# A change to a kernel

A Trainium2 kernel in Tile. Each change is traced through the code before it is run; then its result is given, and at the end why.

## The inputs

From the reference program:

~~~python
D_MODEL = 2048
BATCH = 1
SEQ = 512
DEPTH = 2
MEM_TOKENS = 256
EPS = 1e-6
ROPE_THETA = 10000.0
Q_BLOCK = 128
MLA_HEADS = D_MODEL // 256
QK_NOPE_DIM = 128
QK_ROPE_DIM = 64
QK_HEAD_DIM = QK_NOPE_DIM + QK_ROPE_DIM
V_HEAD_DIM = 128
Q_LORA_RANK = D_MODEL // 4
KV_LORA_RANK = D_MODEL // 8
MLA_WIDTH = MLA_HEADS * V_HEAD_DIM
CONV_WIDTH = D_MODEL // 4
CONV_K = 3
MEM_HEADS = 4
MEM_HEAD_DIM = D_MODEL // 16
MEM_WIDTH = MEM_HEADS * MEM_HEAD_DIM
MIX_WIDTH = MLA_WIDTH + CONV_WIDTH + MEM_WIDTH
IN_SPLITS = (Q_LORA_RANK, KV_LORA_RANK, QK_ROPE_DIM, CONV_WIDTH, CONV_WIDTH, CONV_WIDTH, MEM_WIDTH, MIX_WIDTH)
IN_COLS = Q_LORA_RANK + KV_LORA_RANK + QK_ROPE_DIM + 3 * CONV_WIDTH + MEM_WIDTH + MIX_WIDTH
kernel_name = "hybrid_mla_shortconv_memory_encoder"
_drawn_inputs = setup_inputs
def setup_inputs(seed: int = 0) -> dict:
    key = jax.random.key(seed)
    ks = jax.random.split(key, 16)
    f32 = jnp.float32
    def w(k, shape, fan_in):
        return jax.random.normal(k, shape, f32) * (fan_in ** -0.5)
    def gain(k, shape):
        return 1.0 + 0.02 * jax.random.normal(k, shape, f32)
    x = jax.random.normal(ks[0], (BATCH, SEQ, D_MODEL), f32)
    mem = jax.random.normal(ks[1], (BATCH, MEM_TOKENS, D_MODEL), f32)
    offset = jax.random.randint(ks[2], (BATCH, 1), 0, 4096, dtype=jnp.int32)
    positions = (offset + jnp.arange(SEQ, dtype=jnp.int32)[None, :]).astype(jnp.int32)
    return {
        "x": x,
        "mem": mem,
        "positions": positions,
        "pre_norm_g": gain(ks[3], (DEPTH, D_MODEL)),
        "w_in": w(ks[4], (DEPTH, D_MODEL, IN_COLS), D_MODEL),
        "q_norm_g": gain(ks[5], (DEPTH, Q_LORA_RANK)),
        "w_uq": w(ks[6], (DEPTH, Q_LORA_RANK, MLA_HEADS * QK_HEAD_DIM), Q_LORA_RANK),
        "kv_norm_g": gain(ks[7], (DEPTH, KV_LORA_RANK)),
        "w_ukv": w(ks[8], (DEPTH, KV_LORA_RANK, MLA_HEADS * (QK_NOPE_DIM + V_HEAD_DIM)), KV_LORA_RANK),
        "conv_w": w(ks[9], (DEPTH, CONV_K, CONV_WIDTH), CONV_K),
        "mem_norm_g": gain(ks[10], (DEPTH, D_MODEL)),
        "w_mk": w(ks[11], (DEPTH, D_MODEL, MEM_WIDTH), D_MODEL),
        "w_mv": w(ks[12], (DEPTH, D_MODEL, MEM_WIDTH), D_MODEL),
        "w_o": w(ks[13], (DEPTH, MIX_WIDTH, D_MODEL), MIX_WIDTH),
        "post_norm_g": gain(ks[14], (DEPTH, D_MODEL)),
    }
def setup_inputs(seed=0):
    import zlib
    import numpy as np
    out = dict(_drawn_inputs(seed))
    spreads = {}
    factors = {'q_norm_g': 8.0, 'kv_norm_g': 8.0, 'mem_norm_g': 8.0}
    for name, (base, spread) in spreads.items():
        noise = np.random.default_rng([zlib.crc32(name.encode()), seed]).standard_normal(out[name].shape)
        drawn = base * np.exp(spread * noise) if base else spread * noise
        out[name] = __import__('jax').numpy.asarray(drawn.astype(out[name].dtype))
    for name, factor in factors.items():
        out[name] = (out[name] * factor).astype(out[name].dtype)
    return out
~~~

## The kernel

This version passes the check below. Parts that the changes do not touch are left out, as marked.

~~~python
import concourse.bass as bass
import concourse.tile as tile
from concourse import mybir
from concourse.masks import make_identity
F32 = mybir.dt.float32
F32R = mybir.dt.float32r
I32 = mybir.dt.int32
AF = mybir.ActivationFunctionType
ALU = mybir.AluOpType
AX = mybir.AxisListType
P = 128
D = 2048
S = 512
KT = D // P
NT = S // P
MT = 256
HEADS = 8
NOPE = 128
ROPE = 64
HALF = ROPE // 2
QR_ = 512
KVR = 256
EPS = 1e-6
O_Q, O_KV, O_PE = 0, 512, 768
O_GB, O_GC, O_XI, O_QM, O_G = 832, 1344, 1856, 2368, 2880
# ... lines 26 to 34 left out
def inv_two_pi_parts(n, bits=12):
# ... lines 36 to 38 left out
    parts = []
    for _ in range(n):
        e = 0
        while rest * Fraction(2) ** e < 2 ** (bits - 1):
            e += 1
        m = int(rest * Fraction(2) ** e)
        part = Fraction(m) / Fraction(2) ** e
        parts.append(float(part))
        rest -= part
    return parts
MAGIC = 1.5 * 2.0 ** 23
TWO_PI = 6.283185307179586
# ... lines 51 to 58 stand in the diff
        self.sums, self.then = sums, then
        self.place = place
# ... lines 61 to 67 stand in the diff
        self.pools = raw, hi, lo
        self.ahead, self.loads_ahead, self.more_ahead = ahead, loads_ahead, more_ahead
        self.steps = []
        self.early = 0
        self.queue = []
    def begin_loads(self, n):
        def f():
            self.early = n
            self.load(n)
        return f
    def begin_prep(self, n):
        return lambda: self.prep(n)
    def add(self, fn, units=(), room=0.0, ahead=None):
        self.steps.append((list(units), fn, room, self.ahead if ahead is None else ahead))
    def defer(self, cost, fn):
        self.queue.append((cost, fn))
    def until(self, there):
        while not there():
            self.queue.pop(0)[1]()
    def settle(self):
        while self.queue:
            self.queue.pop(0)[1]()
    def run(self):
        nc = self.nc
        raw, hip, lop = self.pools
        seq = [u for us, *_ in self.steps for u in us]
        tiles, outs = {}, {}
        at = {"load": 0, "prep": 0}
        users = {}
        for c, u in enumerate(seq):
            users.setdefault(u.key, []).append(c)
        after = {a: b for cs in users.values() for a, b in zip(cs, cs[1:])}
        first_more = [c for c, u in enumerate(seq) if u.more is not None and users[u.key][0] == c]
        def move(engine, t, off, src, **kw):
# ... lines 102 to 104 left out
            dst = t[:, off:off + n]
            if len(src.shape) == 3:
                dst = dst.rearrange("p (a b) -> p a b", b=src.shape[2])
            engine.dma_start(dst, src, **kw)
            return off + n
        def load(upto):
            upto = max(upto, self.early)
            while at["load"] < min(upto, len(seq)):
                u = seq[at["load"]]
                for key, srcs in u.loads.items():
                    t = u.place() if u.place else raw.tile([P, 1024], F32, tag="raw", name=f"wr{len(tiles)}")
                    off = 0
                    for src in srcs:
                        off = move(nc.sync, t, off, src)
                    tiles[key] = t[:, :off]
                at["load"] += 1
        def more(c):
            u = seq[c]
            move(nc.gpsimd, tiles[u.key], 0, u.more, accum_op=ALU.add)
        self.load = load
        def prep(upto):
            while at["prep"] < min(upto, len(seq)):
                c = at["prep"]
                load(c + 1)
                while first_more and first_more[0] <= c + self.more_ahead:
                    load(first_more[0] + 1)
                    more(first_more.pop(0))
                u = seq[c]
                src = tiles[u.key]
                for a, b in u.sums:
# ... lines 135 to 137 left out
                if u.alloc is None:
                    hi = hip.tile([P, 1024], F32R, tag="wh", name=f"wh{c}")
                    lo = lop.tile([P, 1024], F32R, tag="wl", name=f"wl{c}")
                else:
                    hi, lo = u.alloc()
                if u.gain is None:
                    for k in range(u.parts):
                        h = slice(k * n // u.parts, (k + 1) * n // u.parts)
                        nc.scalar.copy(hi[:, h], src[:, h])
                        nc.vector.tensor_tensor(lo[:, h], src[:, h], hi[:, h].bitcast(F32), op=ALU.subtract)
                else:
                    gains = u.gain()
                    for k, g in enumerate(gains):
                        h = slice(k * (n // len(gains)), (k + 1) * (n // len(gains)))
# ... lines 152 to 159 stand in the diff
                if c in after and seq[after[c]].more is not None:
                    more(after[c])
        self.prep = prep
        c = 0
        spare = 0.0
        for units, fn, room, ahead in self.steps:
            n = len(units)
            if n:
                load(c + n + self.ahead + self.loads_ahead)
                prep(c + n + ahead)
            fn(*[outs.pop(c + i) for i in range(n)])
            c += n
            spare = min(spare + room, 2.5)
            while self.queue and spare >= self.queue[0][0]:
                cost, put_off = self.queue.pop(0)
                spare -= cost
                put_off()
def encoder(tc, x, xt, mem, memt, positions, columns, w_in, q_norm_g, w_uq, kv_norm_g, w_ukv,
# ... lines 178 to 180 left out
    depth = w_in.shape[0]
    es = ExitStack()
    def pool(name, bufs=1, **kw):
# ... lines 184 to 186 left out
    raw_p = pool("raw", bufs=RAW, reuse_waits="tile")
# ... lines 188 to 192 left out
    dram = pool("dram", space=bass.MemoryType.DRAM)
    pr = Program(nc, raw_p, hi_p, lo_p)
    add = pr.add
    G = {}
# ... lines 197 to 200 left out
    def bank(name="ps", dt=F32):
        return banks.tile([P, 512], dt, tag="bank", name=nm(name))
    def slab(name, dt=F32):
        return slabs.tile([P, D], dt, tag="slab", name=nm(name))
    def scrap(name, w=512, dt=F32):
        return piece.tile([P, 512], dt, tag="piece", name=nm(name))[:, :w]
    def small(w=1, tag="st"):
        return stat.tile([P, w], F32, tag=tag, name=nm(tag))
    def mm3(ps, a, b, first, last, **kw):
        (ah, al), (bh, bl) = a, b
        nc.tensor.matmul(ps, ah, bh, start=first, stop=False, **kw)
        nc.tensor.matmul(ps, ah, bl, start=False, stop=False, **kw)
        nc.tensor.matmul(ps, al, bh, start=False, stop=last, **kw)
    def split_to(hi, lo, src):
        nc.scalar.copy(hi, src)
        nc.vector.tensor_tensor(lo, src, hi.bitcast(F32), op=ALU.subtract)
    def rsqrt_mean(ssq, n, w=1, more=EPS, on=None):
        ms = small(w, "ms")
        (on or nc.gpsimd).tensor_scalar(ms, ssq, 1.0 / n, more, op0=ALU.mult, op1=ALU.add)
        r = small(w, "r")
        nc.gpsimd.tensor_tensor(r, ms, G["mhalf"][:, :w], op=ALU.pow)
# ... lines 222 to 224 left out
    def setup():
        onesr = scrap("ones", P, F32R)
# ... lines 227 to 233 left out
        mhalf = const.tile([P, 4], F32, name="mhalf")
        nc.gpsimd.memset(mhalf, -0.5)
        G.update(ident=identr.bitcast(F32), identr=identr, mhalf=mhalf, junk=const.tile([P, 512], mybir.dt.bfloat16, name="junk"))
# ... lines 237 to 249 left out
    def tables():
# ... lines 251 to 272 left out
        def wave(shift):
            def g():
                q, f, tot, c = (v["scr"][:, i, :] for i in (2, 3, 4, 5))
                name = "cos2" if shift else "sin2"
                dst = G[name] = const.tile([P, NT, 2, HALF], F32, name=name)
# ... lines 278 to 294 left out
        parts = inv_two_pi_parts(5)
# ... lines 296 to 302 left out
    class Left:
        def __init__(self, by_tokens):
            self.by_tokens = by_tokens
            self.ops = {}
        def split(self, name, p, src):
            t = self.ops[name, p] = slab(f"{name}{p}", F32R)
            c = src.shape[-1]
            split_to(t[:, :1024].rearrange("p (k c) -> p k c", c=c), t[:, 1024:].rearrange("p (k c) -> p k c", c=c), src)
# ... lines 311 to 318 left out
    def combine(left, p, a11, a12, a21, a22):
        def put_off(fn, *args, **kw):
            pr.defer(1.2, lambda: fn(*args, **kw))
        def split(name, src):
            pr.defer(1.2, lambda: left.split(name, p, src))
        put_off(nc.vector.tensor_tensor, a22, a22, a21, op=ALU.subtract)
        split("S1", a22)
        put_off(nc.vector.scalar_tensor_tensor, a22, a22, -1.0, a11, op0=ALU.mult, op1=ALU.subtract)
        split("S2", a22)
        put_off(nc.vector.tensor_tensor, a12, a12, a22, op=ALU.add)
        split("S4", a12)
        put_off(nc.vector.tensor_tensor, a21, a11, a21, op=ALU.subtract)
        split("S3", a21)
    def combine_turned(left, x):
        u = slab("sums").rearrange("p (a k c) -> p a k c", a=2, k=4)
        two = range(2)
        def views(p):
            return [x[h][g][:, 4 * p:4 * p + 4, :] for h in two for g in two]
        def split(name, p, src):
            pr.defer(1.2, lambda: left.split(name, p, src))
        def negated(name, p, src):
            t = left.ops[name, p] = slab(f"{name}{p}", F32R)
# ... lines 341 to 374 stand in the diff
        def place():
            if len(kept) % 2 == 0:
                kept.append(slab("B12"))
                return kept[-1][:, :1024]
            kept.append(None)
            return kept[-2][:, 1024:]
        def unit(q, c):
            def of(name, loads=(), more=None, sums=(), then=(), **kw):
                at = {"B11": (0, 0), "B12": (0, 1), "B21": (1, 0), "B22": (1, 1)}
                k = lambda n: (key, n, c)
                return Unit(k(name), {k(to): [block(*at[n], c)] for to, n in loads}, more and block(*at[more], c),
                            [(k(a), k(b)) for a, b in sums], [(k(a), k(b)) for a, b in then], **kw)
            if q == "P1":
                return of("P1" if apart else "T", [("P1" if apart else "T", "B11")])
            if q == "P2":
                return of("P2", [("P2", "B21")])
            if q == "P4":
                return of("T", more="B21", alloc=hold)
            if late:
                return {"P5": lambda: of("T", [("B12", "B12")], sums=[("T", "B12")], place=place),
                        "P6": lambda: of("T", [("B22", "B22")], sums=[("T", "B22")]),
                        "P3": lambda: of("B22", then=[("B12", "B22")]),
                        "P7": lambda: of("B12")}[q]()
            if passes is STEADY and q == "P5":
                return of("T", [("B12", "B12")], sums=[("T", "B12")])
            return {"P5": lambda: of("T", [("T", "B11")] if apart else [], more="B12"), "P6": lambda: of("T", more="B22"),
                    "P3": lambda: of("B22", [("B22", "B22")]), "P7": lambda: of("B22", more="B12")}[q]()
        plus = lambda o, a, b: nc.vector.tensor_tensor(o, a, b, op=ALU.add)
        def ended(q, tt):
            ps = bk[q][tt][:, :w]
            s = {(i, j): slot(i, j, tt) for i in range(2) for j in range(2)}
            if q == "P1":
                if apart:
                    nc.scalar.copy(s[1, 0], ps)
                elif passes is STEADY:
# ... lines 410 to 461 left out
            def f(*ops):
                if c == 0:
                    banks_for(q)
                for tt in range(2):
                    products(q, c, tt, ops[0])
                    if c == 3:
                        ended(q, tt)
            return f
        def two(q, c):
            def f(*ops):
                banks_for(q)
                for tt in range(2):
                    for d in range(2):
                        products(q, c + d, tt, ops[d])
            return f
        def whole(q):
            def f(*ops):
                banks_for(q)
                for tt in range(2):
                    for c in range(4):
                        products(q, c, tt, ops[c])
                    ended(q, tt)
            return f
        def room(q, c):
            if c < 3:
                if passes is STEADY and q == "P5":
                    return 0.4
                return 0.2 if late and q in ("P5", "P6", "P3") else 1.4
            moves = {"P1": shared, "P2": not shared, "P5": apart, "P7": 1 + apart, "P4": apart or direct is not None}
            return (0.2 if late and q in ("P5", "P6", "P3") else 1.4) - 1.4 * moves.get(q, 1)
        out = []
        for k, names in enumerate(passes):
            if names == ["P4"] and hold:
                out.append([(whole("P4"), [unit("P4", c) for c in range(4)], 4.0)])
                continue
            steps = [(step(q, c), [unit(q, c)], room(q, c)) for c in range(4) for q in names]
            if names == ["P7"] and hold:
                steps[1:] = [s + (4,) for s in steps[1:]]
            if by_two and k == 0:
                steps[:2] = [(two(names[0], 0), [unit(names[0], c) for c in range(2)], 0.0, 1)]
            out.append(steps)
        return out
# ... lines 504 to 554 stand in the diff
        X = G["X"][h][g]
        for k in range(4 * a, 4 * a + 4):
            nc.scalar.activation(X[:, k, :], X[:, k, :], AF.Copy, scale=G["g1_0"][:, 8 * g + k:8 * g + k + 1])
    def turned_scale(h, g, p):
        X = G["X"][h][g][:, 4 * p:4 * p + 4, :]
        r = G[f"rx{h}"].rearrange("p (o c) -> p o c", o=1).broadcast_to([P, 4, 256])
        nc.vector.tensor_tensor(X, X, r, op=ALU.mult)
    def transpose_rows(l, t, src, quarters=range(4), on=None):
        if quarters[0] == 0:
            G[f"hT{t}"] = slab("hT").rearrange("p (k c) -> p k c", c=P)
        hT = G[f"hT{t}"]
        g = G[f"g1_{l}"].rearrange("p (k o) -> p k o", o=1)
        for q in quarters:
            ps = bank("hps")
            for j in range(4):
                nc.tensor.transpose(ps[:, j * P:(j + 1) * P], src[:, (4 * q + j) * P:(4 * q + j + 1) * P], G["ident"])
            if (on or (nc.vector if t < 2 else nc.scalar)) is nc.vector:
                nc.vector.tensor_tensor(hT[:, 4 * q:4 * q + 4, :], ps.rearrange("p (j c) -> p j c", j=4),
                                        g[:, 4 * q:4 * q + 4, :].broadcast_to([P, 4, P]), op=ALU.mult)
# ... lines 574 to 581 left out
    def right_half(tt):
        a, b = G.pop(f"hT{tt}"), G.pop(f"hT{tt + 2}")
        left = G["left"]
        pr.defer(1.2, lambda: left.split("A22", tt, b[:, 8:, :]))
        combine(left, tt, a[:, :8, :], a[:, 8:, :], b[:, :8, :], b[:, 8:, :])
    def projection(l):
        def block(cols, w):
            def f(h, j, c):
                r = h * 1024 + c * 256
                return w_in[l, r:r + 256, cols[j]:cols[j] + w].rearrange("(a p) c -> p a c", p=P)
            return f
        C = {}
        def own(*names):
            def f():
                for n in names:
                    C[n] = slab(n).rearrange("p (t c) -> p t c", t=NT)
            return f
        def slot_of(a, b):
            return lambda i, j, tt: C[(a, b)[j]][:, 2 * i + tt, :]
        def fin_u(i, j, tt):
            t = 2 * i + tt
            key = "u", t
            C[key] = C.get(key, 0) + 1
            if C[key] == 2:
                nc.vector.tensor_tensor(C["gc"][:, t, :], C["gc"][:, t, :], C["xi"][:, t, :], op=ALU.mult)
        def fin_g(i, j, tt):
            t = 2 * i + tt
            key = "g", t
            C[key] = C.get(key, 0) + 1
            if j == 1:
                nc.scalar.activation(C["gg"][:, t, :], C["gg"][:, t, :], AF.Silu)
            if C[key] == 2:
                nc.vector.tensor_tensor(C["gb"][:, t, :], C["gb"][:, t, :], C["gg"][:, t, :], op=ALU.mult)
        def own_lat():
            two = [slab("lat") for _ in range(2)]
            C["lat"] = [two[t // 2][:, (t % 2) * 1024:(t % 2) * 1024 + 832] for t in range(NT)]
        lat = lambda i, j, tt: C["lat"][2 * i + tt][:, j * 416:(j + 1) * 416]
# ... lines 619 to 625 stand in the diff
            group(L, (l, 4), 512, block((O_G, O_G + 512), 512), slot_of("ga0", "ga1"), STEADY, skip),
        ]
        owns = [own("gc", "xi"), own("gb", "gg"), own("gm", "qm"), own_lat, own("ga0", "ga1")]
        return C, gs, owns
    def mem_kt(kt, sl=slice(None)):
        return tuple(t.rearrange("p (k c) -> p k c", c=256)[:, kt % 8, sl] for t in G["mT"][kt // 8])
    def mem_steps(l):
        def unit(name, w, kp):
            return Unit((name, l, kp), {(name, l, kp): [w[kp * 256:(kp + 1) * 256, :].rearrange("(a p) c -> p a c", p=P)]},
                        parts=2 if (name, l, kp) == ("mk", 0, 0) else 1)
        def turned(kp):
            def place():
                if kp % 4 == 0:
# ... lines 639 to 645 stand in the diff
                if kp == 0:
                    G["mk"] = [bank("mk") for _ in range(4)]
                    G["mv"] = [bank("mv") for _ in range(2)]
                kh, kl = (a.rearrange("p (j c) -> p j c", j=2) for a in wk)
                for j in range(2):
                    for i in range(4):
                        mm3(G["mk"][i][:, :MT], (kh[:, j, i * P:(i + 1) * P], kl[:, j, i * P:(i + 1) * P]),
                            mem_kt(2 * kp + j), kp == 0 and j == 0, kp == 7 and j == 1)
            return f
        def values(kp):
            def f(wv):
                vh, vl = (a.rearrange("p (j c) -> p j c", j=2) for a in wv)
                for t in range(2):
                    for j in range(2):
                        mm3(G["mv"][t], mem_kt(2 * kp + j, slice(t * P, (t + 1) * P)), (vh[:, j, :], vl[:, j, :]),
                            kp == 0 and j == 0, kp == 7 and j == 1)
                if kp == 7:
                    G.pop("mT")
            return f
        return [s for kp in range(8) for s in ((keys(kp), [turned(kp)] * (l == 0) + [unit("mk", w_mk[l], kp)], 0.8),
                                               (values(kp), [unit("mv", w_mv[l], kp)], 0.8))]
    def kept_away(n, l):
        d = G[n + "d"] = dram.tile([P, D], F32, name=f"{n}d{l}")
        nc.gpsimd.dma_start(d, G.pop(n).rearrange("p a b c -> p (a b c)").bitcast(F32))
    def values_out(l):
        vm = G["Vm"] = slab("Vm", F32R).rearrange("p (s t c) -> p s t c", s=2, t=2)
        for t in range(2):
            r = G["rm"][:, t:t + 1]
            nc.scalar.activation(vm[:, 0, t, :], G["mv"][t], AF.Copy, scale=r)
            nc.vector.scalar_tensor_tensor(vm[:, 1, t, :], G["mv"][t], r, vm[:, 0, t, :].bitcast(F32),
                                           op0=ALU.mult, op1=ALU.subtract)
        kept_away("Vm", l)
    def keys_out(l):
        km = G["Km"] = slab("Km", F32R).rearrange("p (s i c) -> p s i c", s=2, i=4)
        for i in range(4):
            ks = scrap("ks", MT)
            nc.vector.tensor_tensor(ks, G["mk"][i][:, :MT], G["rm_row"], op=ALU.mult)
            split_to(km[:, 0, i, :], km[:, 1, i, :], ks)
        kept_away("Km", l)
    def mem_turned_steps(l):
        def step(q):
            def f(ops):
                for i in range(2):
                    nc.gpsimd.dma_start(G["mTd"][2 * (q // 2) + i, :, (q % 2) * 1024:(q % 2 + 1) * 1024],
                                        ops[i].bitcast(F32))
            return f
        return [(step(q), [Unit(("mT", l, q), {("mT", l, q): [memt[:, 4 * q:4 * q + 4, :]]},
                                gain=lambda q=q: [G[f"gm_{l}"][:, 4 * q + a:4 * q + a + 1] for a in range(4)])])
                for q in range(4)]
# ... lines 695 to 704 left out
    def turn4(view, j, dst=None):
        ps = bank("tps")
# ... lines 707 to 714 left out
        def f():
            ps = turn4(view, c)
            nc.scalar.activation(y_slab(j // 4)[:, j % 4, :], ps, AF.Silu)
        return f
    def conv_turn(l, c, C):
        def f():
            u = turn4(lambda t: C["gc"][:, t, :], c)
            y, w = y_slab(2)[:, c, :], G[f"cw{l}"]
            nc.vector.tensor_scalar_mul(y, u, w[:, 1, c:c + 1])
            nc.vector.scalar_tensor_tensor(y[:, 1:], u[:, :S - 1], w[:, 0, c:c + 1], y[:, 1:], op0=ALU.mult, op1=ALU.add)
            nc.vector.scalar_tensor_tensor(y[:, :S - 1], u[:, 1:], w[:, 2, c:c + 1], y[:, :S - 1],
                                           op0=ALU.mult, op1=ALU.add)
            g = turn4(lambda t: C["gb"][:, t, :], c)
            nc.vector.tensor_tensor(y, y, g, op=ALU.mult)
        return f
    def qm_turn(j, C):
        def f():
            if j == 0:
                G["Qm"] = tuple(slab(n, F32R).rearrange("p (i c) -> p i c", i=4) for n in ("QmH", "QmL"))
            ps = turn4(lambda t: C["qm"][:, t, :], j)
            hi, lo = G["Qm"][0][:, j, :], G["Qm"][1][:, j, :]
            nc.scalar.activation(hi, ps, AF.Copy, scale=SC_MEM)
            nc.vector.scalar_tensor_tensor(lo, ps, SC_MEM, hi.bitcast(F32), op0=ALU.mult, op1=ALU.subtract)
        return f
    def normalise(views, n, gain, by=None):
        junk = scrap("junk", n)
        ssq = small(NT, "ssq4")
# ... lines 742 to 760 left out
    def k_rope(C):
        m = scrap("kpm").rearrange("p (b t s i) -> p b t s i", b=2, t=NT, s=2)
        m1, m2 = m[:, 0], m[:, 1]
        for t in range(NT):
            kp = C["lat"][t][:, O_PE:O_PE + ROPE].rearrange("p (s i) -> p s i", s=2)
# ... lines 766 to 778 left out
        for n, src in enumerate(G["kr"]):
# ... lines 780 to 784 left out
    def latent_turn(l, tag, j):
        def f():
            if j == 0:
                pr.until(lambda: G.get("normalised") == l)
                if tag == "cq":
                    G["cq"] = tuple(slab(n, F32R).rearrange("p (k c) -> p k c", c=S) for n in ("cqH", "cqL"))
                else:
                    both = slab("ckv", F32R).rearrange("p (s k c) -> p s k c", s=2, k=2)
                    G["ckv"] = both[:, 0], both[:, 1]
            views = G["q" if tag == "cq" else "kv"]
            ps = turn4(lambda t: views[t], j)
            H, L = G[tag]
            split_to(H[:, j, :], L[:, j, :], ps)
        return f
    def q_rope_steps(l):
# ... lines 800 to 804 left out
            def f(ch):
                hi, lo = (a.rearrange("p (j c) -> p j c", j=2) for a in ch)
                cH, cL = G["cq"]
                if kp == 0:
                    st["ps"] = [bank("qr") for _ in range(NT)]
                for t in range(NT):
                    sl = slice(t * P, (t + 1) * P)
                    for j in range(2):
                        k = 2 * kp + j
                        mm3(st["ps"][t], (cH[:, k, sl], cL[:, k, sl]), (hi[:, j, :], lo[:, j, :]), k == 0, k == 3)
# ... lines 815 to 827 left out
        def rot(t):
            def g():
                mr = rotate(t, raw_p.tile([P, 1024], F32, tag="raw", name=nm("rm")))
# ... lines 831 to 954 left out
    def mem_head(i):
# ... lines 956 to 960 left out
        return head_iters(12 + i, None, src, MT)
# ... lines 962 to 973 left out
    def spread(n, steps, start=0.0):
        out = {}
        for k, s in enumerate(steps):
            out.setdefault(int(n * start + k * n * (1 - start) / len(steps)), []).append(s)
        return out
    def mixer(l, C, gates, pair2, tail):
        prods, rot, turn = q_rope_steps(l)
        add(mem_fetch)
        put([(g, []) for g in gates[:4]], prods[:1], [(g, []) for g in gates[4:]], prods[1:])
# ... lines 983 to 986 left out
        for t in range(NT):
            fill += [qkv[t]] + ([rot[t + 1]] if t + 1 < NT else []) + [turn[t]]
        its = [it for i in range(4) for it in mem_head(i)]
        m = len(its)
        between = spread(m, fill + qkv[4:])
        for pair in range(4):
            for i in range(2):
                its += mla_head(2 * pair + i, sts[pair])
# ... lines 995 to 1003 stand in the diff
    def y_blocks(p):
        ys = G["ys"]
        a, b = ys[p], ys[2 + p]
        return a[:, :, :256], b[:, :, :256], a[:, :, 256:], b[:, :, 256:]
    def out_proj(l):
        last = l == depth - 1
        st = {"n": [0] * NT, "og": {}, "ssq": {}}
        def og(t):
            if t not in st["og"]:
                st["og"][t] = slab("og")
                st["ssq"][t] = small(4, f"ssqo{t}")
            return st["og"][t]
        def gains(g):
            def f():
                for j in range(2):
                    st["g", g, j] = scrap("g2")
                    nc.gpsimd.dma_start(st["g", g, j], post_norm_g[l, (2 * g + j) * 512:(2 * g + j + 1) * 512]
                                        .partition_broadcast(P))
            return f
        def block(g):
            def f(h, j, c):
                r = h * 1024 + c * 256
                k = (2 * g + j) * 512
                return w_o[l, r:r + 256, k:k + 512].rearrange("(a p) c -> p a c", p=P)
            return f
        def slot(g):
            return lambda i, j, tt: og(2 * i + tt)[:, (2 * g + j) * 512:(2 * g + j + 1) * 512]
        def factor(t):
            if last and t == NT - 1:
                st["r", t] = rsqrt_mean(st["ssq"][t][:, 2:3], D, more=st["pre"], on=nc.vector)
            else:
                tot = small(1, "tot2")
                nc.vector.tensor_reduce(tot, st["ssq"][t], axis=AX.X, op=ALU.add)
                st["r", t] = rsqrt_mean(tot, D, on=nc.vector)
        def fin(g):
            def f(i, j, tt, ps=None):
                t, k = 2 * i + tt, 2 * g + j
                cs = slice(k * 512, (k + 1) * 512)
                def scale():
                    o = st["og"][t][:, cs]
                    src = o if ps is None else ps
                    nc.scalar.activation(G["junk"], src, AF.Square, accum_out=st["ssq"][t][:, k:k + 1])
                    st["n"][t] += 1
                    if st["n"][t] == 4:
                        factor(t)
                    nc.vector.tensor_tensor(o, src, st["g", g, j], op=ALU.mult)
                    if last and t == NT - 1 and st["n"][t] == 3:
                        sums = st["ssq"][t]
                        pre = st["pre"] = small(1, "pre")
                        nc.vector.tensor_reduce(pre, sums[:, :2], axis=AX.X, op=ALU.add)
                        nc.vector.tensor_tensor(pre, pre, sums[:, 3:], op=ALU.add)
                        nc.vector.tensor_scalar(pre, pre, 1.0 / D, EPS, op0=ALU.mult, op1=ALU.add)
                    if st["n"][t] == 4:
                        residual(l, st, t)
                if ps is None:
                    pr.defer(0.7, scale)
                else:
                    if last and g == 1:
                        pr.until(lambda: st["n"][t] == 3)
                    scale()
            return f
        def fetch(t):
            def f():
                st.setdefault("x", {})[t] = slab("xr")
                nc.gpsimd.dma_start(st["x"][t], G["src"][t * P:(t + 1) * P, :])
# ... lines 1069 to 1080 left out
    def residual(l, st, t):
        last = l == depth - 1
        rows = slice(t * P, (t + 1) * P)
# ... lines 1084 to 1092 left out
        def norm():
            xt = st["x"].pop(t)
            halves = [slice(c, c + 1024) for c in (0, 1024)]
            ssq = small(NT, "ssq4")
            for k, h in enumerate(halves):
                nc.scalar.activation(og[:, h], xt[:, h], AF.Square, accum_out=ssq[:, k:k + 1])
            tot = small(1, "tot2")
            nc.vector.tensor_tensor(tot, ssq[:, :1], ssq[:, 1:2], op=ALU.add)
            r = rsqrt_mean(tot, D, on=nc.vector)
# ... lines 1102 to 1105 left out
            pr.defer(0.6, scale)
        pr.defer(1.2, lambda: part(0))
        if last and t == NT - 1:
            pr.defer(0.7, lambda: part(1536, 512))
            pr.defer(0.7, lambda: part(1024, 512))
        else:
            pr.defer(1.2, lambda: part(1024))
        if not last:
            pr.defer(0.0, norm)
    def warm(n):
        ps = bank("warm")
        for k in range(n):
            nc.tensor.matmul(ps[:, (k % 4) * P:(k % 4 + 1) * P], G["onesr"], G["onesr"], start=True, stop=True)
    def put(*passes):
        for steps in passes:
            for s in steps:
                add(*s)
    def weave(steps, extra, every, n=1):
        out, extra = [], list(extra)
        for k, s in enumerate(steps):
            out.append(s)
            if (k + 1) % every == 0:
                out += extra[:n]
                extra = extra[n:]
        return out + extra
    first = ExitStack()
    add(lambda: first.enter_context(tc.manual_schedule(
# ... lines 1133 to 1142 stand in the diff
        G["left"] = L = Left(l > 0)
        C, gs, owns = projection(l)
        def use(L=L):
            G["left"] = L
            G["ys"] = {}
        ms = mem_steps(l)
        if l == 0:
            add(use)
# ... lines 1151 to 1178 stand in the diff
                for f in beside.get(n, ()):
                    add(f)
        else:
            put(ms[:1])
            add(use)
            for n in range(8):
                t, h = n // 2, n % 2
                if h == 0:
                    add(lambda t=t: pr.until(lambda: f"hs{t}" in G))
# ... lines 1188 to 1190 left out
                elif h:
                    add(lambda t=t: right_half(t - 2))
                put(ms[2 * n + 1:2 * n + 3])
                if n == 0:
                    add(lambda: mem_reload(1))
        (a, b), (a1, b1) = gs[0][:2], gs[1][:2]
# ... lines 1197 to 1205 stand in the diff
            def row_away():
# ... lines 1207 to 1219 stand in the diff
            add(lambda: pr.defer(0.0, lambda: combine_turned(G["left"], G["X"])))
        else:
            def row_back():
                G["rm_row"] = scrap("row", 256)
                nc.gpsimd.dma_start(G["rm_row"], G["rmd"])
            add(row_back)
            put(a[:1])
            add(lambda: values_out(1))
# ... lines 1228 to 1249 stand in the diff
        put(g4[:2])
        add(lambda l=l, C=C: latents_begin(l, C))
        put(g4[2:8])
        add(lambda C=C: k_rope(C))
        put(g4[8:16])
        lat = [latent_turn(l, "cq", j) for j in range(4)] + [latent_turn(l, "ckv", j) for j in range(2)] + [k_rope_turn]
        gm = lambda t, C=C: C["gm"][:, t, :]
        more = [(f, []) for f in lat + [qm_turn(j, C) for j in range(4)] + [gate_turn(12 + j, gm, j) for j in range(4)]]
        put(weave(g4[16:], more[:12], 2, 2))
        put(more[12:])
# ... lines 1260 to 1266 left out
        def sums(p):
            def f():
                a, b = G["ys"][p], G["ys"][2 + p]
                left = G["left"]
                pr.defer(1.2, lambda: left.split("A11", p, a[:, :, :256]))
                pr.defer(1.2, lambda: left.split("A22", p, b[:, :, 256:]))
                combine(left, p, a[:, :, :256], b[:, :, :256], a[:, :, 256:], b[:, :, 256:])
# ... lines 1274 to 1281 stand in the diff
        put(*g0[1:])
        def route(l=l):
            if l == depth - 1:
                G["src"], G["dst"] = G["dst"], out[0]
            else:
                G["src"], G["dst"] = x[0], dram.tile([S, D], F32, name="xs")
        add(route)
        put(g1[1][:3])
        add(gains(1))
        put(g1[1][3:], g1[2][:3])
        for t in range(3):
            add(fetch(t))
            put(g1[2][3 * t + 3:3 * t + 6])
        if l + 1 < depth:
            add(lambda: mem_reload(0))
        put(g1[3][:1])
        add(fetch(3))
        put(g1[3][1:], g1[4])
        if l + 1 == depth:
            add(pr.settle)
    with tc.manual_schedule(engines={mybir.EngineType.PE, mybir.EngineType.SP, mybir.EngineType.Pool}):
        pr.run()
    es.close()
_INS = ["positions", "w_in", "q_norm_g", "w_uq", "kv_norm_g", "w_ukv", "w_mk", "w_mv", "w_o", "post_norm_g"]
def kernel(**inputs):
# ... lines 1307 to 1310 left out
    x, mem = np.asarray(inputs["x"]), np.asarray(inputs["mem"])
    columns = np.concatenate([np.asarray(inputs[n]).reshape(-1, P) for n in ("pre_norm_g", "mem_norm_g", "conv_w")]).T
    given = {n: np.asarray(inputs[n]) for n in _INS}
    given.update(
        x=x, mem=mem, columns=columns, inv_freq=np.array(INV_FREQ, np.float32),
        xt=x[0].T.reshape(2, 8, P, 2, 256).transpose(3, 0, 2, 1, 4).reshape(2, 2, P, D),
# ... lines 1317 to 1327 left out
~~~

## The check

Each version is built for the chip and then run in the instruction-level simulator with its race detector on. The run must end, and the outputs must be finite and agree with the reference within bounds. A version can fail by a data race, a semaphore race, a deadlock, NaN or inf, wrong values, a read of memory that it has not written, or a refusal by the build. The simulator fills memory that was never written with NaN and refuses most reads of bytes that still belong to an earlier tile. Tile gives a tile its slot at its first write; tiles of one tag take their slots in the order in which the code first writes them, while other ready work may be reordered; a deadlock over slots is found when the kernel is built.

## Change 1, to the kernel above

~~~diff
--- before.py
+++ after.py
@@ -51,8 +51,7 @@
 PI_DOWN = 3.1415925
 RAW, PIECES, SLABS = 8, 4, 19
 class Unit:
-    def __init__(self, key, loads=None, more=None, sums=(), then=(), place=None, alloc=None, gain=None, parts=1,
-                 beside=None):
+    def __init__(self, key, loads=None, more=None, sums=(), then=(), place=None, alloc=None, gain=None, parts=1):
         self.key = key
         self.loads = loads or {}
         self.more = more
@@ -61,7 +60,6 @@
         self.alloc = alloc
         self.gain = gain
         self.parts = parts
-        self.beside = beside
 class Program:
     def __init__(self, nc, raw, hi, lo, ahead=2, loads_ahead=6, more_ahead=5):
         self.nc = nc
@@ -152,8 +150,6 @@
                         nc.scalar.activation(hi[:, h], src[:, h], AF.Copy, scale=g)
                         nc.vector.scalar_tensor_tensor(lo[:, h], src[:, h], g, hi[:, h].bitcast(F32),
                                                        op0=ALU.mult, op1=ALU.subtract)
-                if u.beside:
-                    u.beside(src)
                 for a, b in u.then:
                     nc.vector.tensor_tensor(tiles[a], tiles[a], tiles[b], op=ALU.add)
                 outs[c] = (hi[:, :n], lo[:, :n])
@@ -341,34 +337,35 @@
             hi, lo = (t[:, o:o + 1024].rearrange("p (k c) -> p k c", k=4) for o in (0, 1024))
             nc.scalar.activation(hi, src, AF.Copy, scale=-1.0)
             nc.vector.scalar_tensor_tensor(lo, src, -1.0, hi.bitcast(F32), op0=ALU.mult, op1=ALU.subtract)
-        def pool_op(o, a, b, op):
-            pr.defer(0.0, lambda: nc.gpsimd.tensor_tensor(o, a, b, op=op))
+        def sum_of(o, a, b, op):
+            pr.defer(1.2, lambda: nc.vector.tensor_tensor(o, a, b, op=op))
         for p in two:
             a11, a12, a21, a22 = views(p)
-            pool_op(u[:, p], a22, a21, ALU.subtract)
+            sum_of(u[:, p], a22, a21, ALU.subtract)
         for p in two:
             split("S1", p, u[:, p])
         for p in two:
-            pool_op(u[:, p], u[:, p], views(p)[0], ALU.add)
+            sum_of(u[:, p], u[:, p], views(p)[0], ALU.add)
         for p in two:
             pr.defer(1.2, lambda p=p: negated("S2", p, u[:, p]))
         for p in two:
-            pool_op(views(p)[1], views(p)[1], u[:, p], ALU.subtract)
+            sum_of(views(p)[1], views(p)[1], u[:, p], ALU.subtract)
         for p in two:
             split("S4", p, views(p)[1])
         for p in two:
-            pool_op(views(p)[2], views(p)[0], views(p)[2], ALU.subtract)
+            sum_of(views(p)[2], views(p)[0], views(p)[2], ALU.subtract)
         for p in two:
             split("S3", p, views(p)[2])
         for p in two:
             split("A22", p, views(p)[3])
     HEAD = [["P1"], ["P2"], ["P5"], ["P6", "P3"], ["P7"], ["P4"]]
+    FIRST = [["P1"], ["P2"], ["P5"], ["P6"], ["P3"], ["P7"], ["P4"]]
     STEADY = [["P1"], ["P5", "P2"], ["P6", "P3"], ["P7"], ["P4"]]
     SECOND = [["P2"], ["P1"], ["P5"], ["P6", "P3"], ["P7"], ["P4"]]
     LATE = [["P2"], ["P1"], ["P5", "P6", "P3"], ["P7"], ["P4"]]
     def group(left, key, w, block, slot, passes, final, hold=None, by_two=False, direct=None):
         bk = {}
-        apart, late = passes is HEAD, passes is LATE
+        apart, late = passes is HEAD or passes is FIRST, passes is LATE
         onto = {"P4": "P6"} if apart else {"P6": "P1", "P7": "P1", "P4": "P1"}
         shared = late or passes is SECOND
         kept = []
@@ -504,51 +501,27 @@
     def turned_load(h, g):
         X = G["X"][h][g] = slab("X").rearrange("p (k c) -> p k c", c=256)
         nc.sync.dma_start(X.rearrange("p k c -> p (k c)"), xt[h, g])
-    def turned_squares(h, g):
-        sq = slab("sq")
-        nc.scalar.activation(sq, G["X"][h][g].rearrange("p k c -> p (k c)"), AF.Square)
-        add_up(sq, 2048)
-        if g:
-            first = G["sq", h]
-            nc.gpsimd.tensor_tensor(first[:, :256], first[:, :256], sq[:, :256], op=ALU.add)
-        else:
-            G["sq", h] = sq
-    def add_up(t, n):
-        while n > 256:
-            n //= 2
-            nc.gpsimd.tensor_tensor(t[:, :n], t[:, :n], t[:, n:2 * n], op=ALU.add)
-    def mem_squares(kp):
-        def f(src):
-            if kp == 0:
-                G["sq", "m"] = slab("sqm")
-            t = G["sq", "m"]
-            acc, new = t[:, :512], t[:, 512:1024]
-            nc.gpsimd.tensor_tensor(new if kp else acc, src, src, op=ALU.mult)
-            if kp:
-                nc.gpsimd.tensor_tensor(acc, acc, new, op=ALU.add)
-            if kp == 7:
-                add_up(t, 512)
+    def row_load(key, src, t):
+        def f():
+            G[key, t] = slab("rows")
+            nc.sync.dma_start(G[key, t], src[t * P:(t + 1) * P, :])
         return f
-    def factor_split(h):
-        red = scrap("red", dt=F32R)
-        split_to(red[:, :256], red[:, 256:], G.pop(("sq", h))[:, :256])
-        G["red", h] = red
-    def factor_columns(h, ps, dst):
-        red = G.pop(("red", h))
-        for t in range(2):
-            for i in range(2):
-                nc.tensor.matmul(ps[:, t * P:(t + 1) * P], red[:, i * 256 + t * P:i * 256 + (t + 1) * P], G["onesr"],
-                                 start=i == 0, stop=i == 1)
-        ms = small(NT, "ssq4")[:, :2]
-        nc.vector.tensor_scalar(ms, ps[:, :256].rearrange("p (t c) -> p t c", c=P)[:, :, 0], 1.0 / D, EPS,
-                                op0=ALU.mult, op1=ALU.add)
-        nc.gpsimd.tensor_tensor(dst, ms, G["mhalf"][:, :2], op=ALU.pow)
-        return dst
+    def row_squares(key, t, ssq):
+        def f():
+            rows = G.pop((key, t))
+            if t % 2 == 0:
+                G[key, "ssq"] = small(NT, "ssq4")
+            nc.scalar.activation(rows, rows, AF.Square, accum_out=G[key, "ssq"][:, t % 2:t % 2 + 1])
+            if t % 2:
+                ms = G.pop((key, "ssq"))[:, :2]
+                nc.vector.tensor_scalar(ms, ms, 1.0 / D, EPS, op0=ALU.mult, op1=ALU.add)
+                nc.gpsimd.tensor_tensor(ssq, ms, G["mhalf"][:, :2], op=ALU.pow)
+        return f
     def factor_row(name, ps, r):
         row = G[name] = scrap("row", 256)
         wide = scrap("wide", 256).rearrange("p (t c) -> p t c", c=P)
+        nc.vector.tensor_copy(wide, r.rearrange("p (t o) -> p t o", o=1).broadcast_to([P, 2, P]))
         for t in range(2):
-            nc.vector.tensor_copy(wide[:, t], r[:, t:t + 1].broadcast_to([P, P]))
             nc.tensor.transpose(ps[:, t * P:(t + 1) * P], wide[:, t], G["ident"])
         nc.vector.tensor_copy(row, ps[:, :256])
     def turned_gain(h, g, a):
@@ -619,7 +592,7 @@
         skip = lambda i, j, tt: None
         L = G["left"]
         gs = [
-            group(L, (l, 0), 512, block((O_GC, O_XI), 512), slot_of("gc", "xi"), HEAD, fin_u),
+            group(L, (l, 0), 512, block((O_GC, O_XI), 512), slot_of("gc", "xi"), HEAD if l else FIRST, fin_u),
             group(L, (l, 1), 512, block((O_GB, O_G + 1024), 512), slot_of("gb", "gg"), HEAD, fin_g),
             group(L, (l, 2), 512, block((O_G + 1536, O_QM), 512), slot_of("gm", "qm"), STEADY, skip),
             group(L, (l, 3), 416, block((0, 416), 416), lat, STEADY, skip),
@@ -639,7 +612,7 @@
                     G.setdefault("mT", []).append((slab("mH", F32R), slab("mL", F32R)))
                 return tuple(t[:, (kp % 4) * 512:(kp % 4 + 1) * 512] for t in G["mT"][kp // 4])
             return Unit(("mT", l, kp), {("mT", l, kp): [memt[:, 2 * kp:2 * kp + 2, :]]}, alloc=place,
-                        gain=lambda: [G[f"gm_{l}"][:, 2 * kp + a:2 * kp + a + 1] for a in range(2)], beside=mem_squares(kp))
+                        gain=lambda: [G[f"gm_{l}"][:, 2 * kp + a:2 * kp + a + 1] for a in range(2)])
         def keys(kp):
             def f(*ops):
                 wk = ops[-1]
@@ -995,9 +968,6 @@
             nxt = tail if pair == 3 else spread(6 if pair == 2 else 8, qkv_steps(l, pair + 1, sts[pair + 1]))
             if pair == 2:
                 nxt.update(pair2)
-            if pair == 1 and l + 1 < depth:
-                for k, s in enumerate(mem_turned_steps(l + 1)):
-                    nxt.setdefault(2 * k + 1, []).append(s)
             for k, v in nxt.items():
                 between[m + 8 * pair + k] = v
         pipeline(its, between, m)
@@ -1133,10 +1103,10 @@
         engines={mybir.EngineType.DVE, mybir.EngineType.Activation})))
     add(setup)
     G["X"] = [[None, None], [None, None]]
-    add(pr.begin_loads(6))
-    add(lambda: turned_load(0, 0))
+    add(pr.begin_loads(5))
+    add(row_load("x", x[0], 0))
     add(pr.begin_loads(8))
-    add(lambda: turned_load(0, 1))
+    add(row_load("x", x[0], 1))
     add(lambda: warm(44))
     G["src"], G["dst"] = x[0], None
     for l in range(depth):
@@ -1151,28 +1121,23 @@
             both = const.tile([P, 6], F32, name="factors")
             rx, rm = both[:, :4], both[:, 4:]
             G["rm"] = rm
-            def columns_of(h):
-                def f():
-                    ps = G["fps"] = bank("fps")
-                    G["fr"] = factor_columns(h, ps, rx[:, 2 * h:2 * h + 2])
-                return f
             def row_of(h):
-                return lambda: factor_row(f"rx{h}", G["fps"][:, 256:], G["fr"])
+                return lambda: factor_row(f"rx{h}", bank("fps"), rx[:, 2 * h:2 * h + 2])
             def left_part(h, g, p):
                 return lambda: G["left"].split(("A11", "A12")[g], p, G["X"][h][g][:, 4 * p:4 * p + 4, :])
-            def squares(h, g):
-                return lambda: turned_squares(h, g)
             def gain(h, g, a):
                 return lambda: turned_gain(h, g, a)
             def scaled(h, g, p):
                 return lambda: turned_scale(h, g, p)
+            def load(h, g):
+                return lambda: turned_load(h, g)
+            xr = [(row_load("x", x[0], t), row_squares("x", t, rx[:, t - t % 2:t - t % 2 + 2])) for t in range(NT)]
+            mr = [(row_load("m", mem[0], t), row_squares("m", t, rm)) for t in range(2)]
             beside = {
-                1: [lambda: turned_load(1, 0)], 2: [squares(0, 0)], 3: [lambda: turned_load(1, 1)],
-                4: [squares(0, 1)], 5: [gain(0, 0, 0)], 6: [gain(0, 0, 1)],
-                7: [lambda: factor_split(0), columns_of(0)], 8: [row_of(0)], 9: [gain(0, 1, 0), squares(1, 0)],
-                10: [scaled(0, 0, 0)], 11: [left_part(0, 0, 0), squares(1, 1)], 12: [scaled(0, 0, 1)],
-                13: [left_part(0, 0, 1), gain(0, 1, 1)], 14: [scaled(0, 1, 0), lambda: factor_split(1), columns_of(1)],
-                15: [left_part(0, 1, 0), row_of(1), lambda: factor_split("m")],
+                1: [load(0, 0)], 3: [xr[0][1], load(0, 1)], 5: [xr[1][1], mr[0][0]], 6: [mr[1][0]], 7: [gain(0, 0, 0)],
+                8: [gain(0, 0, 1), row_of(0)], 9: [scaled(0, 0, 0)], 10: [left_part(0, 0, 0), gain(0, 1, 0)],
+                11: [scaled(0, 0, 1), gain(0, 1, 1)], 12: [left_part(0, 0, 1)], 13: [scaled(0, 1, 0), mr[0][1], load(1, 0)],
+                14: [left_part(0, 1, 0)], 15: [scaled(0, 1, 1), mr[1][1], load(1, 1)],
             }
             for n in range(16):
                 put(ms[n:n + 1])
@@ -1197,9 +1162,8 @@
         add(owns[0])
         if l == 0:
             put(a[:1])
-            add(lambda: factor_columns("m", G["mk"][0][:, MT:], G["rm"]))
-            add(scaled(0, 1, 1))
             add(left_part(0, 1, 1))
+            add(xr[2][0])
             put(a[1:2])
             add(lambda: factor_row("rm_row", G["mk"][1][:, MT:], G["rm"]))
             add(lambda: values_out(0))
@@ -1207,13 +1171,20 @@
                 G["rmd"] = dram.tile([P, MT], F32, name="rmd")
                 nc.gpsimd.dma_start(G["rmd"], G["rm_row"])
             add(row_away)
+            add(xr[3][0])
             put(a[2:3])
             add(lambda: keys_out(0))
             put(a[3:])
             add(first.close)
+            put(b[:1])
+            add(xr[2][1])
+            put(b[1:2])
+            add(xr[3][1])
             for g in range(2):
                 for k in range(2):
                     add(lambda g=g, k=k: pr.defer(0.0, gain(1, 1 - g, k)))
+            put(b[2:])
+            add(row_of(1))
             for g in (1, 0):
                 for k in range(2):
                     add(lambda g=g, k=k: pr.defer(1.2, scaled(1, g, k)))
@@ -1228,22 +1199,27 @@
             put(a[1:2])
             add(lambda: keys_out(1))
             put(a[2:])
-        put(b)
         if l == 0:
             add(positions_load)
+        else:
+            put(b)
         add(owns[1])
         put(a1, b1)
         put(*gs[0][2:])
         if l == 0:
             add(tables)
         put(*gs[1][2:])
-        add(pr.settle)
         add(owns[2])
         put(gs[2][0])
         conv = [(conv_turn(l, c, C), []) for c in range(4)]
         put(weave(gs[2][1] + gs[2][2], conv, 2), *gs[2][3:])
         add(owns[3])
-        put(*gs[3])
+        if l + 1 < depth:
+            add(lambda: G.update(mTd=dram.tile([4, P, D], F32, name="mTd")))
+            for k, steps in enumerate(gs[3]):
+                put(steps, mem_turned_steps(l + 1)[k:k + 1])
+        else:
+            put(*gs[3])
         add(owns[4])
         add(lambda l=l: latents_rows(l))
         g4 = [s for steps in gs[4] for s in steps]
@@ -1274,8 +1250,6 @@
             return f
         last_pair = {0: [(sums(0), []), g0[0][0]], 1: [g0[0][1]], 2: [g0[0][2]], 3: [g0[0][3]],
                      4: [g1[0][0]], 8: [g1[0][1]], 9: [g1[0][2]], 10: [g1[0][3]]}
-        if l + 1 < depth:
-            add(lambda: G.update(mTd=dram.tile([4, P, D], F32, name="mTd")))
         mixer(l, C, gates, {6: [(use_y, []), (low(0), [])], 7: [(low(1), [])]}, last_pair)
         add(sums(1))
         add(gains(0))
~~~

### Trace

1. Hunks in order.
- `Unit`/`prep`: the `beside` hook goes.
- `combine_turned`: sums move from GpSimd (cost 0.0) to VectorE (cost 1.2); slab `sums`, `G["X"]`.
- `FIRST` pass list: `P6` and `P3` become separate passes; `apart` covers it.
- `turned_squares`, `add_up`, `mem_squares`, `factor_split`, `factor_columns` go; `row_load` and `row_squares` come; tags `slab`, `ssq4`; `rx`, `rm`.
- `factor_row`: one broadcast copy for both `t`; tag `piece`.
- Group 0 of layer 0 uses `FIRST`.
- `mem_turned_steps` leaves `mixer`.
- Start: rows of `x` are loaded first; `begin_loads(5)`.
- `row_of` takes its own `bank("fps")`; new `beside` table.
- `xr[2]`, `xr[3]`, `row_of(1)` move in among `a` and `b`.
- `add(pr.settle)` before `owns[2]` goes.
- `mTd` and `mem_turned_steps(l + 1)` are woven into `gs[3]`.

2. Legality of the new operands. `nc.scalar.activation(rows, rows, AF.Square, accum_out=...)` is fp32, SBUF, 2048 wide and in place; `norm` also uses `AF.Square` with `accum_out`, and an elementwise pass reads each element before writing it. `nc.sync.dma_start(G[key, t], src[t*P:(t+1)*P, :])` is fp32 to fp32, [128, 2048], with no cast. The GpSimd `pow` touches only SBUF: `ssq`, `ms`, `mhalf[:, :2]`, written in `setup`, added earlier. `mem` is a parameter of `encoder`, `mem[0]` is [256, 2048], and t = 0, 1 reads rows 0..255. All in bounds.

3. Factor values. At t = 0 `small(NT, "ssq4")` gets column 0, at t = 1 column 1, and `ms` reads `[:, :2]` only. Destination `rx[:, t - t % 2:t - t % 2 + 2]`: t = 1 gives 0:2, t = 3 gives 2:4. `row_of(h)` reads `rx[:, 2h:2h+2]` and turns column t into row entries `t*P..`, so entry c is token 256h + c. `xt` is `x[0].T.reshape(2, 8, P, 2, 256).transpose(3, ...)`, whose first index is the token half of 256, which matches. The rows are raw `x`, so the sum of squares is ungained, as before.

4. Writer before reader, in step order.
- `rx[:, 0:2]`: written n = 5 (`xr[1][1]`), read n = 8 (`row_of(0)`), `rx0` used n = 9.
- `X[0][0]`: loaded n = 1, gains n = 7, 8, scaled p0 n = 9, split 10, p1 11, split 12.
- `X[0][1]`: loaded 3, gains 10, 11, scaled 13 and 15, split 14 and after `a[:1]`.
- `rm`: rows loaded n = 5, 6, squared 13, 15, read by `factor_row("rm_row")` and `values_out(0)` after `a[1:2]`.
- `xr[2]`, `xr[3]`: loaded among `a`, squared after `b[:1]` and `b[1:2]`; `row_of(1)` follows `b[2:]`; `scaled(1, ...)` is deferred after it.
- `X[1][g]`: loaded 13, 15, gains deferred later.
The keys `("x", "ssq")` and `("m", "ssq")` are separate and each is popped at the odd t. Every read has its writer ahead of it.

5. `factor_row` broadcast. `r` is [P, 2], viewed [P, 2, 1] and broadcast to [P, 2, P] into `wide` [P, 2, P]; the zero step lies in the last dim, the partition stays dim 0. Same values as the loop.

6. PSUM slots. `bank` tiles are [128, 512] fp32, one bank each, at most 8. At n = 8 `mk` holds 4 and `mv` 2; `fps` makes 7 and is freed after the row copy. The old `fps` lived from n = 7 to 8 and 14 to 15, so the peak here is no higher. `row_of(1)` comes after `P1` and `P2` of group 0, when `mk` and `mv` have been read out by `keys_out(0)` and `values_out(0)`; `P2` has ended, and with `apart` `P1` was copied out. The write into `G["mk"][0][:, MT:]` is gone; the transposes into `G["mk"][1][:, MT:]` stay after the last `mk` matmul at n = 14, so no open group loses its bits.

7. `FIRST`. `apart` is true, `onto = {"P4": "P6"}`, so the `P6` banks (2, if one per `tt` as `bk[q][tt]` indicates) stay until `P4`. Passes `P3`, `P7` each add 2: four live. Units: `P6` is `T` plus `B22`, `P3` loads key `B22`, `P7` adds `B12` to it; the order of users per key (`T`: P5, P6, P4; `B22`: P3, P7) is as under `HEAD`. `room` handles it through `apart`. `products` and `banks_for` are left out.

8. Raw slots under `FIRST`. `RAW` = 8. The four `T` tiles live from P5 to P4 and the four `B22` from P3 to P7, 8 in all, the same set as under `HEAD`. Could a load ahead block? After `P3` no new load belongs to group 0; loads ahead reach `c + n + 8` into group 1's `P5` (`T`, 4 new). At P7 c = 0, index reach is 9 units: P7 0..3, P4 0..3, then group 1 `T0`. That load waits for `B22[0]`, freed by the prep of P7 c = 0, which depends on no later SP instruction. The tail of the sequence (P7, P4) equals `HEAD`'s, so the reach there is unchanged. At P3 c = 0..3 the reach ends at most at unit P4 c = 3, no new slot.

9. Deferred operands. Does group 0's `P5` find `S1` etc. in `left.ops`? The queue after `b`: 4 scalings at 1.2, then `combine_turned` appends 8 sums and 10 splits, now all 1.2: 22 items, 26.4 units against 16.8 before. A step gives at most 1.4 room, so about one item per step. Steps before `P5`: `a1`, `b1` = 8, draining the 4 scalings, the 2 first sums and `S1` p0, p1 at best; `P1`, `P2` end rooms are lower (`room` gives 1.4 when the move is 0, 0 when 1). Whether `products` calls `pr.until` on a missing operand is in the left-out lines. In the passing version `S1` sat 6 items deep with 12 fewer... correction: there `b`, `a1`, `b1` all preceded, 12 steps. The margin is now tight, and `FIRST` delays `P3` to give the queue four more steps. Without such a call a missing operand would raise at build; the printed lines do not show one.

10. Removed `pr.settle`. What is left in the queue at `owns[2]`? `fin_u` and `fin_g` are issued directly, not deferred. Group 0 after `b1` has 20 steps and group 1 another 20, well above 22 items. In layer 1 the queue holds `right_half` items, all consumed by groups 0 and 1 before their products. `tables` may defer work; `k_rope` reads its tables some 50 steps later, with room at nearly each. No reader is stranded.

11. `mem_turned_steps(l + 1)`. `gs[3]` under `STEADY` has 5 passes; `[k:k + 1]` gives q = 0..3 for k = 0..3 and nothing at k = 4. `mTd` is created before, and step q writes `mTd[2*(q//2)+i, :, (q%2)*1024:...]`, covering all four planes in both halves. `mem_reload(0)` comes among the steps of `out_proj`, later; the dependency on the DRAM tile is tracked. `gm_1` is made in left-out setup lines. Extra raw slot: unit `mT` q = 0 sits after P1, with 4 `T` live, then `B12`/`P2` transient tiles; q = 2 after P6/P3 has 4 `T` + 4 `B22` live, 8 of 8. Its load needs a ninth slot, freed only by the prep of P7 c = 0.

12. Following that. `prep` runs units in sequence: `mT` q = 2 is prepped before P7 c = 0. Its prep is `nc.scalar.activation(hi, src, ...)` and the VectorE `scalar_tensor_tensor`, waiting on the SP load, which waits on a raw slot. `T` tiles are last read at P4, `B22` at P7: all eight are held. The prep of P7 c = 0 reads only `B22[0]` with its accumulate DMA, and ScalarE and VectorE are outside the final `manual_schedule` (PE, SP, Pool; `first` is closed), so they may run it first. But it writes tag `wh`/`wl` tiles, and tiles of one tag are first written in code order: `mT`'s `wh` comes before. P7's units have no `alloc`, so P7 uses `wh`. So `wh(P7,0)` waits on `wh(mT2)`, which waits on the load, which waits on the release of `B22[0]`, which waits on `wh(P7,0)`. In `STEADY` P1 loads key `T` (not `apart`), kept by P5, P6, P4, confirming the four.

13. Weighing. Steps 2 to 10 close or rest on left-out lines; step 9 is a possible build error only. Step 12 is a cycle over `raw` slots on every schedule, and it would be found at build as a deadlock.

Verdict before the run: it deadlocks (chance of passing: 22 in 100).

### Result

The version deadlocked.

~~~text
DeadlockException: Deadlock detected!
Tile wr90_2759 (needed by I-2760, InstDMACopy from kernel.py::106) is waiting for a slot of tag 'raw' of pool 'raw' (bufs=8); all of that tag's slots are held by wr72_2348, wr73_2366, wr74_2384, wr75_2402, wr86_2633, wr87_2669, wr88_2705, wr89_2750.
If the tiles on a line above must be live at the same time, raise bufs= for their tag or give some of them another tag.
  line 1298, in kernel: with tile.TileContext(nc) as tc:
~~~

## Trying a fix

Steps 11 and 12 found this fault: `wr90` is unit `mT` q = 2, `wr72` to `wr75` are group 3's `T` tiles, and `wr86` to `wr89` its `B22` tiles, filling `bufs=8`. A repair must put q = 2 behind `P7`.

~~~diff
--- before.py
+++ after.py
@@ -1217,6 +1217,7 @@
         if l + 1 < depth:
             add(lambda: G.update(mTd=dram.tile([4, P, D], F32, name="mTd")))
-            for k, steps in enumerate(gs[3]):
-                put(steps, mem_turned_steps(l + 1)[k:k + 1])
+            turned = mem_turned_steps(l + 1)
+            for steps, extra in zip(gs[3], (turned[:1], turned[1:2], [], turned[2:3], turned[3:])):
+                put(steps, extra)
         else:
             put(*gs[3])
~~~

The `P7` units now precede `mT` q = 2 in the prep order, so their preps free the four `B22` tiles without it. q = 3 follows `P4`, whose preps free the `T` tiles before it. Both still precede `mem_reload(0)`. The placements of q = 0 and q = 1 were already passed by the slot allocation. The remaining risk is a later fault in the mixer or layer 1, in slabs or in deferred operands, that the deadlock hid. Chance of passing: 77 in 100.

The patched version passed the check.

The run confirms that the build now finds slots and that the check passes; the patched version was not run on a chip. The patch cures the fault for the check. It gives up q = 2's place between `P6`/`P3` and `P7`, and q = 3's place between `P7` and `P4`. "A repair must put q = 2 behind `P7`" is too strong: the message also offers more `bufs` or another tag. Moving q = 3 behind `P4` was not tested alone.

## Why change 1 failed

A tag's live tiles cannot outnumber its `bufs`, which is the count that the message reports, and tiles of one tag are first written in code order, which is one of the check's rules. The cycle needs a load into `raw` whose prep precedes the preps that free the full tag. In the original kernel the `mem_turned_steps` ran in `mixer` at `pair == 1`, outside any group, where no `T` or `B22` tile waits on a later prep.

On a chip. The build stops while the instructions are being ordered, so no program exists and nothing reaches a chip.

The trace in hindsight. Steps 11 and 12 decided it and hold.

False steps:
- Step 9, "`P1`, `P2` end rooms are lower": `shared` is false, so P1 keeps 1.4; only P2 gives 0.
- Step 9, "at best" for the eight items drained before `P5`: `spare` can enter with 2.5, and seven rooms of 1.4 add 9.8, enough for ten items of 1.2.
- Step 9, "four more steps": the first P3 moves from second to fifth, three steps.
- Step 10, "some 50 steps later": at least 84 (20 + 28 + 28 + 8).

Steps 7, 9, 10 and 11 (`gm_1`) rested on left-out lines. Step 9's missing operand is settled: tracing reached scheduling, and the patched version passed with the same queue and without the `pr.settle` before `owns[2]`.

To carry over. When a unit that loads into a pooled tag is woven between the passes of a group, count the tiles of that tag held across the insertion point against `bufs`. If they fill it, check whether their last readers are ordered after the new unit's own prep.
